# A change to a kernel

A Trainium2 kernel in raw Bass. Each change is traced through the code before it is run; then its result is given, and at the end why.

## The inputs

From the reference program:

~~~python
D_MODEL = 1024
BATCH = 1
SEQ = 512
DEPTH = 2
HEAD_DIM = 64
N_Q_HEADS = 8
N_KV_HEADS = 2
ATTN_WIDTH = N_Q_HEADS * HEAD_DIM
KV_WIDTH = N_KV_HEADS * HEAD_DIM
LRU_HEADS = 4
LRU_WIDTH = LRU_HEADS * HEAD_DIM
CONV_GROUPS = 4
CONV_WIDTH = CONV_GROUPS * HEAD_DIM
MIX_WIDTH = ATTN_WIDTH + LRU_WIDTH + CONV_WIDTH
IN_SPLITS = (ATTN_WIDTH, KV_WIDTH, KV_WIDTH, LRU_WIDTH, LRU_WIDTH, CONV_WIDTH, CONV_WIDTH, CONV_WIDTH)
IN_PROJ_WIDTH = sum(IN_SPLITS)
WINDOW = 128
BLOCK = 128
LRU_CONV_K = 4
SHORT_CONV_K = 3
LRU_C = 8.0
D_FF = ((8 * D_MODEL // 3 + 127) // 128) * 128
N_SUBLAYERS = 3
N_MOD = 3 * N_SUBLAYERS
EPS = 1e-6
NEG_INF = -1e30
GRID_W = 64
CTX_LEN = 256
N_MIXERS = 4
QBLOCK = 128
ROPE_BASE = 10000.0
LN_EPS = 1e-5
RMS_EPS = 1e-6
NEG_INF_2 = -1e30
DEEPNORM_ALPHA = (2.0 * DEPTH) ** 0.25
DEEPNORM_BETA = (8.0 * DEPTH) ** -0.25
MLA_HEADS = 16
MLA_NOPE_DIM = 64
MLA_ROPE_DIM = 32
MLA_V_DIM = 64
MLA_Q_LORA = 384
MLA_KV_LORA = 256
NA_HEADS = 16
NA_ROWS = 8
def setup_inputs(seed=0):
    out = dict(first_inputs(seed))
    for name, value in second_inputs(seed + 1).items():
        if name != "x":
            out[name + "_2"] = value
    return out
def setup_inputs(seed=0):
    import zlib
    import numpy as np
    out = dict(_drawn_inputs(seed))
    spreads = {}
    factors = {'attn_sinks': 2.971,
     'lru_gate_a_b': 8.0,
     'lru_gate_x_b': 8.0,
     'g_final': 2.831,
     'ctx_2': 5.454,
     'ada_b_2': 8.0,
     'ffn_conv_b_2': 37.583,
     'mla_q_norm_2': 8.0,
     'mla_kv_norm_2': 8.0,
     'mla_w_qb_2': 4.497,
     'na_rpb_2': 64.0}
    for name, (base, spread) in spreads.items():
        noise = np.random.default_rng([zlib.crc32(name.encode()), seed]).standard_normal(out[name].shape)
        drawn = base * np.exp(spread * noise) if base else spread * noise
        out[name] = jnp.asarray(drawn.astype(out[name].dtype))
    for name, factor in factors.items():
        out[name] = (out[name] * factor).astype(out[name].dtype)
    return out
~~~

## The kernel

This version passes the check below. Parts that the changes do not touch are left out, as marked.

~~~python
import numpy as np
import concourse.bass as bass
from concourse import mybir
F32 = mybir.dt.float32
F32R = mybir.dt.float32r
ACT = mybir.ActivationFunctionType
ALU = mybir.AluOpType
AX_X = mybir.AxisListType.X
ds = bass.ds
P = 128
D = 1024
S = 512
C = 256
KD = D // P
DEPTH = 2
FF = 2816
FC = FF // P
HALVES = ((0, 12), (12, FC - 12))
GP = 256
# ... lines 20 to 30 left out
PROLOGUE = 8
Q32 = 32
SUM_SLOTS = 6
T = C + S
NH = 16
PER = 4
# ... lines 37 to 39 left out
ROWS = S // GRID
# ... lines 41 to 44 left out
        self.at = {}
# ... lines 46 to 52 left out
        self.eng, self.sem, self.n = eng, sem, 0
    def step(self, ins):
        ins.then_inc(self.sem, 1)
        self.n = self.n + 1
        return self.n
    def wait(self, value):
        self.eng.wait_ge(self.sem, value)
# ... lines 60 to 102 left out
def gu_step(w, half, norm_first, gemv, conv=None, N=S, ctx=False):
    k0, n = HALVES[half]
    wp = weight_panels(w)
    return dict(kind="gu", iters=n // 2, shapes=[(KD, 2 * P)] * 2, n=n, wait_h=norm_first, gemv=gemv, conv=conv, k0=k0, N=N, ctx=ctx,
                dma=lambda i, j: [(None, wp[:, :, ds((j if conv is None else 1 - j) * FF + k0 * P + (i * 2 if j else i) * (P if j else 2 * P), 2 * P)])],
                totals=dict(g_read=n // 2, product=n // 2, hid_hi=n // 2, hid_lo=n // 2,
                            g_affine=n // 2 if conv is not None else 0, g_conv=n // 2 if conv is not None else 0,
                            u_affine=n // 2 if conv is not None else 0))
SUMS = {None: {}, "ln": {}, "square": dict(squared=KD, square_summed=1), "mean": dict(mean_summed=1)}
# ... lines 112 to 115 left out
    return dict(squared=KD - n, pre_summed=1)
def dn_step(w, half, gate, gemv, N=S, ctx=False, sums=None):
    k0, nk = HALVES[half]
    wp = weight_panels(w)
    return dict(kind="dn", iters=KD // 2, shapes=[(nk, P)] * 2, nk=nk, gate=gate, gemv=gemv, N=N, ctx=ctx, sums=sums,
                dma=lambda i, j: [(None, wp[:, k0:k0 + nk, ds(j * P + i * (2 * P), P)])],
                totals=dict(down0=KD // 2, down1=KD // 2, **(squares_before_tail(1) if sums == "square" else SUMS[sums])))
def proj_step(dma, gate, gemvs=(), ctx_gate=None, sums=None, order=tuple(range(KD))):
    return dict(kind="proj", iters=2, shapes=[(KD, 2 * P)] * 2, gate=gate, gemvs=list(gemvs), ctx_gate=ctx_gate, sums=sums, order=order, N=S, ctx=False,
                dma=dma, totals=dict(proj0=2, proj1=2, **(squares_before_tail(2) if sums == "square" else SUMS[sums])))
# ... lines 126 to 129 left out
def plan_block2(a, col, last_dn):
    steps = []
# ... lines 132 to 164 left out
def mla_in_step(a):
# ... lines 166 to 171 left out
    return dict(kind="mla_in", iters=1, shapes=[(KD, hi - lo) for lo, hi in spans] + [(KD, P)],
                dma=dma,
                totals=dict(low_out=4, low_sq=5, low_sum=2, low_dev=2, low_full=5, low_hi=5, low_lo=5,
                            pe_rot=1, pe_key=1, rope_in=48))
def mla_step(a):
# ... lines 177 to 186 left out
    return dict(kind="mla", iters=n, shapes=[(3, PER * DQ), (2, PER * P)], dma=dma,
                totals=dict(fill_made=11 * n, fill_out=11 * n, q_rot=n,
# ... lines 189 to 194 left out
def na_step(a):
    w = weight_panels(a["na_w_qkv_2"][0])
    def dma(i, j):
        kind, n = NA_PANELS[j]
# ... lines 199 to 202 left out
    return dict(kind="na", iters=1, shapes=[(KD, 2 * P)] * len(NA_PANELS), dma=dma,
                totals=dict(fill_made=na_made(32), fill_out=33, bias_in0=PER // 2 * n * 16 * ROWS, bias_in1=PER // 2 * n * 16 * ROWS,
# ... lines 205 to 222 left out
    kind, n = part[0], part[1]
# ... lines 224 to 227 left out
    return sum(1 for m in range(f + 1) if not na_ends(na_parts(m)[-1]))
def norm_step(mode, A, B=None, N=S, ctx=False, dst="h", then=None, fused=False):
    tot = {}
    if mode != "mod_h":
        tot.update(deviation=1)
    if mode == "ln_x":
        tot.update(centred=KD)
# ... lines 235 to 238 left out
    if mode in ("rms_x", "ln_x"):
        tot.update(x_new=KD)
    if mode in ("rms_h", "mod_h") or then:
        tot.update(h_full=KD, h_hi=KD, h_ready=KD)
    return dict(kind="norm", mode=mode, A=A, B=B, N=N, ctx=ctx, dst=dst, then=then, fused=fused, totals=tot)
def rms_step(then, tail, mods, g=None):
# ... lines 245 to 247 left out
        tot.update(half_used=1, half_added=1, squared=2 * n, square_summed=2)
    if g is not None:
        tot.update(x_new=KD)
    return dict(kind="rms", then=then, tail=tail, mods=mods, g=g, totals=tot)
def ln_step(tail, A, B, then):
# ... lines 253 to 255 left out
        tot.update(ctx_used=1)
    return dict(kind="ln", tail=tail, A=A, B=B, then=then, totals=tot)
def end_step(tail, A, B):
    return dict(kind="end", tail=tail, A=A, B=B,
                totals=dict(half_used=1, half_added=1, mean_summed=2, centred=2 * KD, squared=2 * KD, square_summed=2, deviation=2, r_made=2, r_spread=2,
                            x_scaled=2 * KD, x_new=2 * KD, o_tr=4, o_out=4))
# ... lines 262 to 269 stand in the diff
        gn = lambda s: col["g_norm"] + (l * 3 + s) * KD
        w_gu, w_dn = (a["w_ffn1_gu"][l], a["w_ffn2_gu"][l]), (a["w_ffn1_down"][l], a["w_ffn2_down"][l])
        free = [(8, 14, 18, 23), (55, 61, 65, 70)][l]
        before = steps[-1] if l else None
        steps += [rms_step((m(1), m(0)), before, mods_step(l * MOD_PANELS + 8, m(0), m(2), plus=[(m(1), gn(0))])),
# ... lines 275 to 301 left out
def mixer_step(a, l, gemvs):
# ... lines 303 to 314 left out
    return dict(kind="mixer", iters=1, shapes=[(KD, 2 * P)] * 8, dma=dma, l=l, gemvs=list(gemvs), w=a["w_in"][l],
                totals=dict(in_evac=13, mix_fill=5, lconv=2, gates_mm=2, gates_r=2, gates_i=2, lru_t=1, lru_m=1, lru_q=1, lru_a=1, lru_s=1, v_turned=1, v_in=1,
# ... lines 317 to 327 left out
def build(nc, a, out):
    rows = vector_rows(a)
    col, at = {}, 0
    for name, ap in rows:
        col[name] = at
        at += ap.shape[0]
    n_rows = at
    row_tiles = -(-n_rows // P)
    assert row_tiles == 7 and col["ada_b"] == col["b_mod"] + 2 * G_ADA
    PLAN = plan_block1(a, col)
    PLAN = PLAN + plan_block2(a, col, PLAN[-1])
    n_panels, n_gemvs, n_groups, raw_count = 0, 0, 0, [0, 0]
    for st in PLAN:
# ... lines 341 to 357 left out
    streams = [st for st in PLAN if st["shapes"]]
    for st, following in zip(streams, streams[1:] + [None]):
        st["following"] = following
    for before, st in zip(PLAN, PLAN[1:]):
        st["pre"] = before if before["kind"] in ("rms", "ln") else None
    totals = Counts()
    for st in PLAN:
# ... lines 365 to 368 left out
    place = [0]
    def sb(name, shape, dt=F32, at=None):
        size = 4 * int(np.prod(shape[1:]))
        off = place[0] if at is None else at
        if at is None:
            place[0] += -(-size // 32) * 32
        assert base + off + size <= nc.sbuf_usable_end, (name, base + off + size, nc.sbuf_usable_end)
        return nc.alloc_sbuf_tensor_at(name, shape, dt, offset=base + off)
    x = sb("x", [P, KD * S])
    hc_at = place[0]
    hc = sb("hc", [P, KD * C])
    h_at = place[0]
# ... lines 381 to 386 left out
    g_raw = sb("g_raw", [P, 2, KD, GP])
    acc = sb("acc", [P, 2, GP])
    hid = place[0]
    hid_hi = sb("hid_hi", [P, 12 * S], F32R)
    hid_lo = sb("hid_lo", [P, 12 * S], F32R)
    tmp = place[0]
    gate_t = sb("gate_t", [P, 2, S])
    prod_t = sb("prod_t", [P, 2, S])
    squares = sb("squares", [P, 8, S], at=tmp)
    unit_t = sb("unit_t", [P, 2, S])
    full_t = sb("full_t", [P, 2, S])
    rstd = sb("rstd", [P, S])
    modc = sb("modc", [P, MOD_COLS])
    colv = sb("colv", [P, row_tiles * P])
    c_col = sb("c_col", [P, 3 * KD])
    ident = sb("ident", [P, P])
    mean_m = sb("mean_m", [P, P])
    eps = sb("eps", [P, 2])
    spare = place[0]
# ... lines 406 to 411 stand in the diff
    mk = sb("mk", [P, S], at=hid + 8192)
    mv = sb("mv", [P, 4, P], at=hid + 10240)
    lx = sb("lx", [P, 2, S], at=hid + 12288)
    lg = sb("lg", [P, 2, S], at=hid + 16384)
    sbt = sb("sbt", [P, 2, S], at=tmp + 8192)
    sct = sb("sct", [P, 2, S], at=tmp + 4096)
    sxt = sb("sxt", [P, 2, S], at=hid + 28672)
# ... lines 419 to 467 left out
    sums_t = sb("sums_t", [P, 2 * SUM_SLOTS, 2, 2, 4], at=spare + 12288 + 512 + 384 + 4 * Q32)
# ... lines 469 to 478 left out
    bias_w = (sb("bias_w0", [P, 2, ROWS, WIDE], at=tmp), sb("bias_w1", [P, 2, ROWS, WIDE], at=tmp + 12288))
    na_mask = sb("na_mask", [P, 3, KC_], at=tmp + 3072)
    table = sb("table", [8 * 15, 2, 64], at=spare)
    wide = nc.dram_tensor("bias_rows", [QC, NH * 15 * WIDE], F32, kind="Internal").ap()
    ps_all = nc.alloc_psum_tensor("ps_all", [P, 8, S], F32)
    ps_g, ps_u, ps_d = ps_all[:, 0:2, :], ps_all[:, 2:4, :], ps_all[:, 4:6, :]
# ... lines 485 to 495 stand in the diff
    def whole(g, i):
# ... lines 497 to 502 stand in the diff
        return mq[:, k, :] if k < 4 else lt[:, k - 4, :] if k < 6 else sxt[:, k - 6, :]
# ... lines 504 to 547 left out
    def _(sp):
        def load_panel(st, i, j):
            parts = st["dma"](i, j)
            if not (st["p0"] == 0 and isinstance(i, int) and i == 0 and j < 2):
                sp.wait_ge(sem["w_split_lo"], number(st, i, j) - 1)
            for where, ap in parts:
                dst = w_view(raw, j % 2, st["shapes"][j])
                if where and where[0] == "cols":
                    dst = dst[:, :, where[1]:where[1] + where[2]]
                elif where and where[0] == "k":
                    dst = dst[where[3]:where[4], where[1]:where[2], :]
                sp.dma_start(dst, ap).then_inc(sem[f"raw_in{j % 2}"], 16)
        def gemv_ap(g, i=0):
            g, i = whole(g, i)
            g = G_ORDER[g]
            if g < G_ADA:
                l, w = g // MOD_PANELS, a["w_mod"]
                off = (g % MOD_PANELS) * GP
            else:
# ... lines 567 to 578 stand in the diff
            sp.wait_ge(sem["table_zero"], 1)
            for t in range(2):
# ... lines 581 to 585 left out
                    sp.dma_start(wide[q, t * 120 * WIDE:(t + 1) * 120 * WIDE].rearrange("(m n) -> m n", n=WIDE), table[:, t, 15 - q:15 - q + WIDE]).then_inc(sem["wide_in"], 16)
        early = None
# ... lines 588 to 601 stand in the diff
                    load_panel(st, 0, n)
                sp.wait_ge(sem["down1"], b["down1"])
                sp.dma_start(alibi[:, :, :], a["k_alibi"]).then_inc(sem["misc_in"], 16)
                sp.dma_start(sinks, a["attn_sinks"][l:l + 1, :].broadcast_to([P, NQ])).then_inc(sem["misc_in"], 16)
                for m, name in enumerate(("lru_gate_a_w", "lru_gate_x_w")):
                    for h in range(4):
                        q = HD * (h % 2)
                        sp.wait_ge(sem["consts"], 4)
# ... lines 610 to 612 left out
                for j, n in ((2, 0), (3, 1), (4, None), (5, 2), (6, None), (7, 3), (None, 4)):
                    if j is not None:
# ... lines 615 to 621 stand in the diff
                    load_panel(st, 0, j)
                sp.wait_ge(sem["h_ready"], b["h_ready"])
# ... lines 624 to 626 left out
            elif st["kind"] == "na":
# ... lines 628 to 660 left out
                load_panel(early, 0, 1)
            elif st["shapes"] and st["kind"] in ("gu", "dn", "proj", "mla"):
                def one(i, g, loaded=False):
                    for j in range(0 if loaded else len(st["shapes"])):
                        load_panel(st, i, j)
                    gemvs = half_of(st["gemvs"], i) if st["kind"] == "proj" else ()
# ... lines 667 to 679 stand in the diff
                    one(1, None)
                    continue
                if st.get("gemv") is not None and G_ORDER[st["gemv"]] == G_ADA:
                    for i in range(st["iters"]):
                        one(i, st["gemv"])
                    continue
                start = 0
                if st["p0"] == 0:
                    one(0, st.get("gemv"), True)
                    start = 1
                with sp.Fori(start, st["iters"]) as i:
# ... lines 691 to 697 stand in the diff
        b = PLAN[-1]["base"]
        for t in range(4):
# ... lines 700 to 704 left out
    def _(pool):
        pool.memset(mean_m[:, :], 1.0 / D).then_inc(sem["consts"], 1)
        pool.memset(eps[:, 0:1], EPS_RMS).then_inc(sem["consts"], 1)
        pool.memset(eps[:, 1:2], EPS_LN).then_inc(sem["consts"], 1)
        pool.memset(gate_w[:, :, :, :], 0.0).then_inc(sem["consts"], 1)
# ... lines 710 to 728 left out
        def h_low(b, n, k, N, full, to):
            hi, lo = to
# ... lines 731 to 735 left out
        for st in PLAN:
# ... lines 737 to 742 left out
            elif st["kind"] == "mixer":
                for j in range(7):
                    split_lo(ahead(st, 0, j, True))
                for n, k in enumerate(MIX_ORDER):
                    pool.wait_ge(sem["h_hi"], b["h_hi"] + n + 1)
                    hi, lo = mix_rows(k)
# ... lines 749 to 800 left out
    def rms_act(st, b, act, split_hi_part):
        tail = st["tail"]
        def square(h):
# ... lines 804 to 806 left out
            else:
                act.wait_ge(sem[f"{name}1"], b[f"{name}1"])
# ... lines 809 to 815 stand in the diff
            act.wait_ge(sem["h_full"], b["h_full"] + n + 1)
# ... lines 817 to 828 stand in the diff
            if tail and n == 1:
                square(1)
            if tail and n == 2:
                deviation(1)
            if tail and n in (3, 6):
                split_hi_part(follow, n // 6)
    def ln_act(st, b, act, split_hi):
        tail = st["tail"]
        square_of = squares.rearrange("p k n -> p (k n)")
        def square(n):
            h, k = n // KD, n % KD
            act.wait_ge(sem["centred"], b["centred"] + n + 1)
            nc.scalar.activation(square_of[:, half(k, h)], x[:, half(k, h)], ACT.Square).then_inc(sem["squared"], 1)
        def deviation(h):
            act.wait_ge(sem["square_summed"], b["square_summed"] + h + 1)
            nc.scalar.activation(dev_col[:, 2 * h:2 * h + 2], ln_stats[h][:, 0:2], ACT.Sqrt, bias=eps[:, 1:2]).then_inc(sem["deviation"], 1)
        def high(n):
            h, k = n // KD, n % KD
            act.wait_ge(sem["h_full"], b["h_full"] + n + 1)
            nc.scalar.activation(h_hi[:, half(k, h)], scaled[:, n % 2, :], ACT.Identity, bias=lbs_col[:, k:k + 1]).then_inc(sem["h_hi"], 1)
# ... lines 849 to 866 left out
    def end_act(st, b, act):
        square_of = squares.rearrange("p k n -> p (k n)")
        c_b = st["B"]
        def square(n):
            h, k = n // KD, n % KD
            act.wait_ge(sem["centred"], b["centred"] + n + 1)
            nc.scalar.activation(square_of[:, half(k, h)], x[:, half(k, h)], ACT.Square).then_inc(sem["squared"], 1)
        def deviation(h):
            act.wait_ge(sem["square_summed"], b["square_summed"] + h + 1)
            nc.scalar.activation(dev_col[:, 2 * h:2 * h + 2], ln_stats[h][:, 0:2], ACT.Sqrt, bias=eps[:, 1:2]).then_inc(sem["deviation"], 1)
# ... lines 877 to 1004 left out
        def deviation(n):
            act.wait_ge(sem["low_sum"], b["low_sum"] + n + 1)
            pair = ((ps_g[:, 1, :], ps_s[:, 0:C]), (ps_u[:, 1, :], ps_mod[:, 0:C]))[n]
            for o, i_ in zip((low_rstd[n][:, C:T], low_rstd[n][:, 0:C]), pair):
                ins = nc.scalar.activation(o, i_, ACT.Sqrt, scale=float(D) / (LQ, LKV)[n], bias=eps[:, 0:1])
            ins.then_inc(sem["low_dev"], 1)
# ... lines 1011 to 1119 left out
    def na_act(st, b, act, split_hi):
        permuted = dict(j=GRID // QC, q=QC)
        def fill_out(f, bank):
            parts = na_parts(f)
# ... lines 1124 to 1189 left out
    def _(act):
        ch = Chain(act, sem["act_chain"])
# ... lines 1192 to 1204 left out
        def split_hi(target):
            if target is None:
                return
            st, i, j = target
            if in_parts(st):
                split_first(target)
                split_second(target)
                return
            act.wait_ge(sem[f"raw_in{j % 2}"], raw_need(st, i, j))
            if not (st["p0"] == 0 and isinstance(i, int) and i == 0 and j < 2):
                act.wait_ge(sem["panel_used"], number(st, i, j) - 1)
            nc.scalar.activation(w_view(w_hi, j % 2, st["shapes"][j]), w_view(raw, j % 2, st["shapes"][j]),
                                 ACT.Copy).then_inc(sem["w_split_hi"], 1)
# ... lines 1218 to 1226 left out
        def norm_squares(st, k):
# ... lines 1228 to 1230 left out
            nc.scalar.activation(squares[:, k, 0:N], buf[:, k * N:(k + 1) * N], ACT.Square).then_inc(sem["squared"], 1)
        def norm_deviation(st):
            b, N = st["base"], st["N"]
            act.wait_ge(sem["square_summed"], b["square_summed"] + 1)
            nc.scalar.activation(rstd[:, 0:N], ps_s[:, 0:N], ACT.Sqrt, bias=eps[:, 1:2]).then_inc(sem["deviation"], 1)
# ... lines 1236 to 1238 left out
            nc.scalar.activation(dst_of(st)[0][:, k * N:(k + 1) * N], full_t[:, k % 2, 0:N], ACT.Copy).then_inc(sem["h_hi"], 1)
        for st in PLAN:
# ... lines 1241 to 1260 stand in the diff
                    act.wait_ge(sem["hc_tr"], k + 1)
                    nc.scalar.activation(hc[:, k * C:(k + 1) * C], ps_u[:, k % 2, 0:C], ACT.Copy).then_inc(sem["hc_in"], 1)
            elif st["kind"] == "norm":
                buf, N = src(st)
                if st["mode"] != "mod_h":
                    if "squared" in st["totals"]:
                        for n in ("x_in", "down0", "down1", "proj0", "proj1", "x_new"):
# ... lines 1268 to 1271 left out
                        for k in range(KD):
                            if st["mode"] == "ln_x":
                                act.wait_ge(sem["centred"], b["centred"] + k + 1)
                            nc.scalar.activation(squares[:, k, 0:N], buf[:, k * N:(k + 1) * N], ACT.Square).then_inc(sem["squared"], 1)
                        act.wait_ge(sem["square_summed"], b["square_summed"] + 1)
                    else:
                        act.wait_ge(sem["square_summed"], b["square_summed"])
                    e = eps[:, 1:2] if st["mode"] == "ln_x" else eps[:, 0:1]
                    act.wait_ge(sem["consts"], 4)
                    nc.scalar.activation(rstd[:, 0:N], ps_s[:, 0:N], ACT.Sqrt, bias=e).then_inc(sem["deviation"], 1)
# ... lines 1282 to 1291 left out
            elif st["kind"] == "gu":
# ... lines 1293 to 1299 left out
                def one(i, last):
# ... lines 1301 to 1315 left out
                    else:
                        wc, bc = st["conv"]
                        for c in range(2):
                            cc = st["k0"] + i * 2 + c
                            ins = nc.scalar.activation(gate_t[:, c, 0:N], ps_g[:, c, 0:N], ACT.Identity,
                                                       scale=colv[:, ds(wc + 2 * FC + st["k0"] + FC + c + i * 2, 1)], bias=colv[:, ds(bc + FC + st["k0"] + c + i * 2, 1)])
# ... lines 1322 to 1327 left out
                        for c in range(2):
                            ins = nc.scalar.activation(prod_t[:, c, 0:N], ps_u[:, c, 0:N], ACT.Identity,
                                                       scale=colv[:, ds(wc + 2 * FC + st["k0"] + c + i * 2, 1)], bias=colv[:, ds(bc + st["k0"] + c + i * 2, 1)])
# ... lines 1331 to 1365 left out
                                nc.scalar.activation(squares.rearrange("p k n -> p (k n)")[:, w], v[:, w], ACT.Square).then_inc(sem["squared"], 1)
# ... lines 1367 to 1389 left out
        gemvs = st["gemvs"]
# ... lines 1391 to 1669 left out
    def na_pe(st, b, pe, triple, sum_squares):
        p0 = st["p0"]
        def fill(f, bank):
            parts = na_parts(f)
            if parts is None:
                return
            for m, part in enumerate(parts):
# ... lines 1677 to 1680 left out
                for k in range(KD):
                    x_in = [t[:, k * S:(k + 1) * S] for t in (h_hi, h_lo)]
                    c_in = [t[:, k * C:(k + 1) * C] for t in (ch_hi, ch_lo)]
# ... lines 1684 to 1762 left out
                weigh(u - 1)
        weigh(NA_ALL - 1)
# ... lines 1765 to 1779 stand in the diff
                if b["deviation"]:
                    pe.wait_ge(sem["deviation"], b["deviation"])
            for j in range(2):
                if st["sums"] == "mean":
                    pe.wait_ge(sem[f"{name}{j}"], b[f"{name}{j}"] + i + 1)
                for c in range(per):
                    k = j * per + c
                    if st["sums"] == "square":
                        pe.wait_ge(sem["squared"], b["squared"] + i * (2 * per) + k + 1)
# ... lines 1789 to 1791 left out
            if last:
                ins.then_inc(sem["square_summed" if st["sums"] == "square" else "mean_summed"], 1)
# ... lines 1794 to 1801 left out
        def sum_squares(st):
            b, N = st["base"], st["N"]
            for k in range(KD):
                pe.wait_ge(sem["squared"], b["squared"] + k + 1)
                ins = nc.tensor.matmul(ps_s[:, 0:N], mean_m[:, :], squares[:, k, 0:N], start=(k == 0), stop=(k == KD - 1))
            ins.then_inc(sem["square_summed"], 1)
        def sum_half(st, h):
# ... lines 1809 to 1812 left out
            for m, k in enumerate([0] + ks):
                if m:
                    pe.wait_ge(sem["squared"], b["squared"] + h * len(ks) + m)
# ... lines 1816 to 1818 left out
            ins.then_inc(sem["square_summed"], 1)
        def spread_half(st, h):
            pe.wait_ge(sem["r_made"], st["base"]["r_made"] + h + 1)
            for t in (2 * h, 2 * h + 1):
                ins = nc.tensor.matmul(stats[h][:, (t - 2 * h) * P:(t - 2 * h + 1) * P], r_col[:, t:t + 1].broadcast_to([P, P]), ident[:, :], start=True, stop=True)
            ins.then_inc(sem["r_spread"], 1)
# ... lines 1825 to 1832 stand in the diff
            name = tail_name(tail)
            pe.wait_ge(sem[f"{name}1"], b[f"{name}1"] - 1)
# ... lines 1835 to 1857 left out
        def ln_pe(st):
# ... lines 1859 to 1864 left out
            pe.wait_ge(sem["deviation"], b["deviation"])
# ... lines 1866 to 1906 left out
            pe.wait_ge(sem["deviation"], b["deviation"])
# ... lines 1908 to 1940 left out
        def ln_squares(st, h):
            b = st["base"]
            pe.wait_ge(sem["squared"], b["squared"] + (h + 1) * KD)
# ... lines 1944 to 1950 left out
            ins.then_inc(sem["square_summed"], 1)
        def ln_spread(st, h):
            pe.wait_ge(sem["r_made"], st["base"]["r_made"] + h + 1)
# ... lines 1954 to 1956 left out
        def first_panel(st, banks, j=0):
# ... lines 1958 to 1960 left out
            for h in range(2):
                for k in range(KD):
# ... lines 1963 to 1981 left out
                    if pre["tail"] and st["kind"] != "mla_in" and n == 4:
                        spread_half(pre, 1)
# ... lines 1984 to 1988 left out
        pe.wait_ge(sem["consts"], 4)
# ... lines 1990 to 2025 stand in the diff
                for k in range(KD):
                    if k >= 2:
                        pe.wait_ge(sem["hc_in"], k - 1)
                    for t in range(2):
                        ins = nc.tensor.transpose(ps_u[:, k % 2, t * P:(t + 1) * P], c_rows[:, t, k * P:(k + 1) * P], ident[:, :])
# ... lines 2031 to 2173 left out
        dve.wait_ge(sem["gemv_reduced"], st["need"])
        for lo, hi, bias in st["spans"]:
# ... lines 2176 to 2185 left out
    def rms_dve(st, b, dve, ch):
        V = nc.vector
        tail = st["tail"]
        scale, shift = st["then"]
# ... lines 2190 to 2199 left out
        def turn_over(h):
            dve.wait_ge(sem["deviation"], b["deviation"] + h + 1)
            V.reciprocal(r_col[:, 2 * h:2 * h + 2], dev_col[:, 2 * h:2 * h + 2]).then_inc(sem["r_made"], 1)
        def full(n):
# ... lines 2204 to 2211 left out
            V.scalar_tensor_tensor(scaled[:, n % 2, :], x[:, half(k, h)], s_, stats[h][:, 0:HT], ALU.mult, ALU.mult).then_inc(sem["h_full"], 1)
# ... lines 2213 to 2221 left out
        if st["g"] is not None:
            ch.link(V.tensor_tensor(gs_col, modc[:, scale:scale + KD], colv[:, st["g"]:st["g"] + KD], ALU.mult))
# ... lines 2224 to 2232 stand in the diff
            low_part(n - 1)
            if tail and n == 1:
                add_half(1)
            if tail and n == 4:
                turn_over(1)
# ... lines 2238 to 2245 left out
    def ln_dve(st, b, dve, ch):
        V = nc.vector
        tail = st["tail"]
        scale, shift = (modc[:, c0:c0 + KD] for c0 in st["then"])
# ... lines 2250 to 2267 left out
        def turn_over(h):
            dve.wait_ge(sem["deviation"], b["deviation"] + h + 1)
            V.reciprocal(r_col[:, 2 * h:2 * h + 2], dev_col[:, 2 * h:2 * h + 2]).then_inc(sem["r_made"], 1)
# ... lines 2271 to 2310 left out
    def end_dve(st, b, dve, ch):
        V = nc.vector
        tail = st["tail"]
# ... lines 2314 to 2327 left out
        def turn_over(h):
            dve.wait_ge(sem["deviation"], b["deviation"] + h + 1)
            V.reciprocal(r_col[:, 2 * h:2 * h + 2], dev_col[:, 2 * h:2 * h + 2]).then_inc(sem["r_made"], 1)
        def scale(n):
            h, k = n // KD, n % KD
            if k == 0:
                dve.wait_ge(sem["squared"], b["squared"] + (h + 1) * KD)
# ... lines 2335 to 2358 left out
        dve.wait_ge(sem["squared"], b["squared"] + k + 1)
        ins = nc.vector.tensor_tensor(squares[:, 0, :], squares[:, 0, :], squares[:, k, :], ALU.add)
# ... lines 2361 to 2564 left out
    def na_dve(st, b, dve, ch):
        V = nc.vector
        s_ = lambda n, t: stat[:, 8 * (n % 2) + 2 * t:8 * (n % 2) + 2 * t + 2]
        def most(n):
# ... lines 2569 to 2575 left out
            V.tensor_reduce(s_(n, 1), pair, AX_X, ALU.max, negate=True).then_inc(sem["s_max"], 1)
# ... lines 2577 to 2596 left out
    def _(dve):
        ch = Chain(dve, sem["dve_chain"])
# ... lines 2599 to 2606 stand in the diff
            seen = []
            for t in range(16 if two else 8):
                k = t // 2 if two else t
                cc = (KD * (1 + t % 2) if two else 0) + k
                s, o, w = c_col[:, cc:cc + 1], acc[:, t % 2, :], g_raw[:, slot, k, :]
                if t >= 2:
                    ch.wait(seen[t - 2])
                    ins = nc.vector.scalar_tensor_tensor(o, w, s, o, ALU.mult, ALU.add)
                else:
# ... lines 2616 to 2624 stand in the diff
            for k in range(KD):
                v = buf[:, k * N:(k + 1) * N]
                nc.vector.tensor_tensor(v, v, ps_s[:, 0:N], ALU.subtract).then_inc(sem["centred"], 1)
        def turn_deviation(st):
            N = st["N"]
            dve.wait_ge(sem["deviation"], st["base"]["deviation"] + 1)
            ch.link(nc.vector.reciprocal(rstd[:, 0:N], rstd[:, 0:N]))
        def inner_new(st, k):
# ... lines 2633 to 2636 left out
            nc.vector.tensor_scalar(v, unit, at(colv, st["A"]), at(colv, st["B"]), ALU.mult, ALU.add).then_inc(sem["x_new"], 1)
# ... lines 2638 to 2646 left out
        n_gemv = [0, 0]
        for st in PLAN:
            b = st["base"]
# ... lines 2650 to 2664 stand in the diff
                rms_dve(st, b, dve, ch)
            elif kind == "ln":
# ... lines 2667 to 2669 left out
            elif kind == "norm":
# ... lines 2671 to 2673 left out
                A = lambda k: cols_of[:, st["A"] + k:st["A"] + k + 1]
                B = lambda k: cols_of[:, st["B"] + k:st["B"] + k + 1]
# ... lines 2676 to 2680 left out
                if mode != "mod_h":
                    dve.wait_ge(sem["deviation"], b["deviation"] + 1)
                    ch.link(nc.vector.reciprocal(rstd[:, 0:N], rstd[:, 0:N]))
                for k in range(KD):
# ... lines 2685 to 2692 left out
                    if "h_full" in st["totals"]:
                        if b["h_ready"] + k >= 2:
                            dve.wait_ge(sem["h_ready"], b["h_ready"] + k - 1)
                        scale, shift, given = A(k), None if st["B"] is None else B(k), unit
                        if st["then"]:
                            dve.wait_ge(sem["x_new"], b["x_new"] + k + 1)
                            scale, shift = (modc[:, c0 + k:c0 + k + 1] for c0 in st["then"])
                            given = v
                        nc.vector.tensor_scalar(full_t[:, k % 2, 0:N], given, scale, shift, ALU.mult, ALU.add).then_inc(sem["h_full"], 1)
# ... lines 2702 to 2866 left out
~~~

## The check

Each version is built for the chip and then run in the instruction-level simulator with its race detector on. The run must end, and the outputs must be finite and agree with the reference within bounds. A version can fail by a data race, a semaphore race, a deadlock, NaN or inf, wrong values, a read of memory that it has not written, or a refusal by the build. The simulator fills memory that was never written with NaN and refuses most reads of bytes that still belong to an earlier tile.

## Change 1, to the kernel above

~~~diff
--- before.py
+++ after.py
@@ -262,8 +262,7 @@
 def mods_step(need, lo, hi, plus=(), half=()):
     return dict(kind="mods", need=need, spans=[(lo, hi, lo)] if isinstance(lo, int) else lo, plus=plus, half=half, totals={})
 def plan_block1(a, col):
-    steps = [dict(kind="load", totals=dict(row_tile=7, row_col=7, x_tr=KD, x_in=KD, c_act=1, squared=KD, square_summed=2)),
-             dict(kind="prologue", gemvs=range(PROLOGUE), totals={})]
+    steps = [dict(kind="prologue", gemvs=range(PROLOGUE), totals=dict(c_turned=1, row_tile=7, row_col=7, x_tr=KD, x_in=KD, c_act=1, rows_squared=4, vector_done=PROLOGUE // 2 - 1))]
     M = 2 * MOD_PANELS
     for l in range(DEPTH):
         m = lambda k: l * M + k * KD
@@ -406,6 +405,11 @@
     r_sb = sb("r_sb", [P, S], at=spare + 8192)
     row_in = sb("row_in", [P, row_tiles, P], at=hid)
     x_rows = sb("x_rows", [P, 4, D], at=hid + 4096)
+    g_first = [g_raw[:, n, :, :] for n in range(2)]
+    g_first += [sb(f"g_first_{n}", [P, KD, GP], at=hid + 20480 + 8192 * n)[:, :, :] for n in range(3)]
+    g_first += [sb(f"g_first_{n + 3}", [P, KD, GP], at=tmp + 8192 * n)[:, :, :] for n in range(3)]
+    row_squares = sb("row_squares", [P, D], at=h_at + 4 * KD * S)
+    c_in = sb("c_in", [3 * KD, P], at=h_at + 4 * KD * S + 4 * D)
     c_rows = sb("c_rows", [P, 2, D], at=g_raw_at + 8192)
     x_out = sb("x_out", [P, 4, D], at=hid)
     mq = sb("mq", [P, 4, S], at=hid)
@@ -485,11 +489,12 @@
     scaled = ps_all[:, 2:4, 0:HT]
     stats = ps_all[:, 7, :], ps_all[:, 5, :]
     dev_col, r_col, gs_col, ga_col = rstd[:, 0:4], rstd[:, 4:8], rstd[:, 8:8 + KD], rstd[:, 8 + KD:8 + 2 * KD]
+    row_sums = rstd[:, 36:40]
     lgs_col, lga_col, lbs_col, lgb_col = (small[:, 128 + n * KD:128 + (n + 1) * KD] for n in range(4))
     ln_stats = ps_all[:, 5, :], ps_all[:, 7, :]
     ps_mod, ps_s = ps_all[:, 6, :], ps_all[:, 7, :]
     names = sorted(set(totals.at) | {"raw_in0", "raw_in1", "w_split_hi", "w_split_lo", "panel_used",
-                                     "gemv_in0", "gemv_in1", "gemv_done", "gemv_reduced", "fold_made", "rows_in", "const_in", "x_rows_in", "c_rows_in",
+                                     "gemv_in0", "gemv_in1", *(f"first_in{n}" for n in range(PROLOGUE)), "c_in", "gemv_done", "gemv_reduced", "fold_made", "rows_in", "const_in", "x_rows_in", "c_rows_in",
                                      "consts", "act_chain", "dve_chain", "pool_chain", "stored", "table_in", "table_zero", "wide_in",
                                      "part_used", "w_part_hi", "w_part_lo"})
     sem = {n: nc.alloc_semaphore(n) for n in names}
@@ -497,6 +502,8 @@
         return (g + i, 0) if isinstance(i, int) else (g, i)
     def group_of(st, g):
         return st["group0"] + (0 if st.get("gemv") is not None else list(st["gemvs"]).index(g))
+    def sum_place(st, g):
+        return g if st["kind"] == "prologue" else SUM_SLOTS * (group_of(st, g) % 2)
     def gemv_slot(st, g):
         return (g - st["gemvs"][0] + (0 if st["order"] is MIX_ORDER else 1)) % 2
     def mixed(k):
@@ -567,12 +574,15 @@
                 l, w = (g - G_ADA) // ADA_PANELS, a["ada_w_2"]
                 off = ((g - G_ADA) % ADA_PANELS) * GP
             return weight_panels(w[l])[:, :, ds(off + i * GP, GP)]
-        for t in range(row_tiles):
-            for name, ap in rows:
-                lo, hi = max(col[name], t * P), min(col[name] + ap.shape[0], (t + 1) * P)
-                if lo < hi:
-                    sp.dma_start(row_in[lo - t * P:hi - t * P, t, :], ap[lo - col[name]:hi - col[name], :]).then_inc(sem["rows_in"], 16)
+        for name, ap in rows[:3]:
+            sp.dma_start(c_in[col[name]:col[name] + KD, :], ap).then_inc(sem["c_in"], 16)
         sp.dma_start(ident[:, :], a["k_ident"]).then_inc(sem["const_in"], 16)
+        def load_rows():
+            for t in range(row_tiles):
+                for name, ap in rows:
+                    lo, hi = max(col[name], t * P), min(col[name] + ap.shape[0], (t + 1) * P)
+                    if lo < hi:
+                        sp.dma_start(row_in[lo - t * P:hi - t * P, t, :], ap[lo - col[name]:hi - col[name], :]).then_inc(sem["rows_in"], 16)
         def load_tokens(name, dst, sem_name):
             sp.dma_start(dst[:, :, :], a[name][0].rearrange("(t p) n -> p t n", p=P)).then_inc(sem[sem_name], 16)
         def load_biases():
@@ -588,14 +598,14 @@
         for st in PLAN:
             b = st["base"]
             if st["kind"] == "prologue":
-                for n, g in enumerate(st["gemvs"]):
-                    if g >= 1:
-                        sp.wait_ge(sem["gemv_done"], max(g - 1, 0) if n else g)
-                    sp.dma_start(g_raw[:, n % 2, :, :], gemv_ap(g)).then_inc(sem[f"gemv_in{n % 2}"], 16)
-                    if g == 0:
-                        load_tokens("x", x_rows, "x_rows_in")
-                    if g in (3, 5):
-                        load_panel(streams[0], 0, g // 4)
+                load_tokens("x", x_rows, "x_rows_in")
+                for g in st["gemvs"]:
+                    sp.dma_start(g_first[g], gemv_ap(g)).then_inc(sem[f"first_in{g}"], 16)
+                    if g == 1:
+                        load_rows()
+                    if g == 3:
+                        load_panel(streams[0], 0, 0)
+                load_panel(streams[0], 0, 1)
             elif st["kind"] == "mixer":
                 l = st["l"]
                 for n in range(2):
@@ -615,7 +625,7 @@
                         load_panel(st, 0, j)
                     if n is not None and n < len(st["gemvs"]):
                         g = st["gemvs"][n]
-                        sp.wait_ge(sem["gemv_done"], g)
+                        sp.wait_ge(sem["gemv_done"], g - PROLOGUE + 1)
                         sp.dma_start(g_raw[:, 0, :, :], gemv_ap(g)).then_inc(sem["gemv_in0"], 16)
             elif st["kind"] == "mla_in":
                 for j in range(4):
@@ -667,13 +677,13 @@
                     for n, gg in enumerate(gemvs):
                         slot = gemv_slot(st, gg)
                         if st["order"] is MIX_ORDER and gg == st["gemvs"][0]:
-                            sp.wait_ge(sem["gemv_done"], gg)
+                            sp.wait_ge(sem["gemv_done"], gg - PROLOGUE + 1)
                         else:
                             sp.wait_ge(sem["h_ready"], b["h_ready"])
-                            sp.wait_ge(sem["gemv_done"], gg - 1)
+                            sp.wait_ge(sem["gemv_done"], gg - PROLOGUE)
                         sp.dma_start(g_raw[:, slot, :, :], gemv_ap(gg)).then_inc(sem[f"gemv_in{slot}"], 16)
                     if g is not None:
-                        sp.wait_ge(sem["gemv_done"], g + i)
+                        sp.wait_ge(sem["gemv_done"], g - PROLOGUE + 1 + i)
                         sp.dma_start(g_raw[:, 0, :, :], gemv_ap(g, i)).then_inc(sem["gemv_in0"], 16)
                 if st["kind"] == "proj":
                     one(0, None, st is early)
@@ -691,7 +701,7 @@
                     one(i, st.get("gemv"))
                 if st["p0"] == 0:
                     load_biases()
-                    sp.wait_ge(sem["gemv_done"], PROLOGUE)
+                    sp.wait_ge(sem["gemv_reduced"], PROLOGUE)
                     load_tokens("ctx_2", c_rows, "c_rows_in")
                 elif st is streams[1]:
                     spread_biases()
@@ -809,7 +819,7 @@
             for k in tail_of(tail):
                 nc.scalar.activation(squares.rearrange("p k n -> p (k n)")[:, half(k, h)], x[:, half(k, h)], ACT.Square).then_inc(sem["squared"], 1)
         def deviation(h):
-            act.wait_ge(sem["square_summed"], b["square_summed"] + (h + 1 if tail else 0))
+            act.wait_ge(sem["square_summed"], b["square_summed"] + h + 1)
             nc.scalar.activation(dev_col[:, 2 * h:2 * h + 2], stats[h][:, 0:2], ACT.Sqrt, bias=eps[:, 0:1]).then_inc(sem["deviation"], 1)
         def high(n):
             h, k = n // KD, n % KD
@@ -817,12 +827,10 @@
             c0 = st["then"][1] + k
             nc.scalar.activation(h_hi[:, half(k, h)], scaled[:, n % 2, :], ACT.Identity, bias=modc[:, c0:c0 + 1]).then_inc(sem["h_hi"], 1)
         act.wait_ge(sem["consts"], 4)
-        nc.scalar.activation(rstd[:, 32:33], eps[:, 0:1], ACT.Sqrt)
         if tail:
+            nc.scalar.activation(rstd[:, 32:33], eps[:, 0:1], ACT.Sqrt)
             square(0)
-        deviation(0)
-        if not tail:
-            deviation(1)
+            deviation(0)
         follow = tail and ahead(tail, tail["iters"] - 1, 1, True)
         for n in range(2 * KD):
             high(n)
@@ -1241,20 +1249,28 @@
             b = st["base"]
             if st.get("inside"):
                 continue
-            if st["kind"] == "load":
+            if st["kind"] == "prologue":
+                act.wait_ge(sem["c_turned"], 1)
+                nc.scalar.activation(c_col[:, :], ps_u[:, 0, 0:3 * KD], ACT.Silu).then_inc(sem["c_act"], 1)
+                def x_copy(k):
+                    act.wait_ge(sem["x_tr"], k + 1)
+                    nc.scalar.activation(x[:, k * S:(k + 1) * S], ps_g[:, k % 2, :], ACT.Copy).then_inc(sem["x_in"], 1)
+                act.wait_ge(sem["x_rows_in"], 16)
+                for k in range(4):
+                    nc.scalar.activation(row_squares[:, :], x_rows[:, k, :], ACT.Square, accum_out=row_sums[:, k:k + 1]).then_inc(sem["rows_squared"], 1)
+                    act.wait_ge(sem["rows_squared"], k + 1)
+                    x_copy(k)
                 for t in range(row_tiles):
                     act.wait_ge(sem["row_tile"], t + 1)
                     n = min(P, n_rows - t * P)
                     nc.scalar.activation(colv[:, t * P:t * P + n], ps_d[:, t % 2, 0:n], ACT.Copy).then_inc(sem["row_col"], 1)
-                act.wait_ge(sem["row_col"], row_tiles)
-                nc.scalar.activation(c_col[:, :], colv[:, 0:3 * KD], ACT.Silu).then_inc(sem["c_act"], 1)
-                for k in range(KD):
-                    act.wait_ge(sem["x_tr"], k + 1)
-                    nc.scalar.activation(x[:, k * S:(k + 1) * S], ps_g[:, k % 2, :], ACT.Copy).then_inc(sem["x_in"], 1)
-                act.wait_ge(sem["x_in"], KD)
-                for k in range(KD):
-                    nc.scalar.activation(squares[:, k, :], x[:, k * S:(k + 1) * S], ACT.Square).then_inc(sem["squared"], 1)
-                split_hi((streams[0], 0, 0))
+                for k in range(4, KD):
+                    x_copy(k)
+                    if k == 6:
+                        split_hi((streams[0], 0, 0))
+                act.wait_ge(sem["consts"], 4)
+                for h in range(2):
+                    nc.scalar.activation(dev_col[:, 2 * h:2 * h + 2], row_sums[:, 2 * h:2 * h + 2], ACT.Sqrt, bias=eps[:, 0:1], scale=1.0 / D).then_inc(sem["deviation"], 1)
                 split_hi((streams[0], 0, 1))
             elif st["kind"] == "context":
                 for k in range(KD):
@@ -1765,15 +1781,62 @@
     @block.tensor
     def _(pe):
         def reduce_gemv(st, g, n=1):
+            pe.wait_ge(sem["gemv_done"], g - PROLOGUE + 1 + n)
+            fold_group(st, g, n)
+        def reduce_first(st, g):
+            if g < PROLOGUE - 2:
+                pe.wait_ge(sem["vector_done"], g // 2 + 1)
+            else:
+                pe.wait_ge(sem["gemv_done"], 1)
+            fold_group(st, g, 1)
+        def fold_group(st, g, n):
             group = group_of(st, g)
-            pe.wait_ge(sem["gemv_done"], g + n)
             first, both = G_ORDER[g], G_ORDER[g] >= G_ADA
-            parts = sums_t[:, SUM_SLOTS * (group % 2):SUM_SLOTS * (group % 2) + n, :, :, :]
+            place = sum_place(st, g)
+            parts = sums_t[:, place:place + n, :, :, :]
             outs = [(2 * first, True, both), (CTX_COL + 2 * (first - G_ADA) if both else 2 * first, both, True)]
             for t, (c0, start, stop) in enumerate(outs):
                 for q in range(4):
                     ins = nc.tensor.matmul(ps_mod[q * Q32:(q + 1) * Q32, c0:c0 + 2 * n], fold[:, :], parts[:, :, t, :, q], start=start, stop=stop)
             ins.then_inc(sem["gemv_reduced"], 1)
+        def prologue_pe(st):
+            n_in = sum(1 for t in range(row_tiles) for name, ap in rows
+                       if max(col[name], t * P) < min(col[name] + ap.shape[0], (t + 1) * P))
+            def whole_gemv(g):
+                pe.wait_ge(sem[f"first_in{g}"], 16)
+                for h in range(2):
+                    for k in range(KD):
+                        ins = nc.tensor.matmul(ps_mod[:, 2 * g + h:2 * g + h + 1], g_first[g][:, k, h * P:(h + 1) * P], c_col[:, k:k + 1], start=(k == 0), stop=(k == KD - 1))
+                ins.then_inc(sem["gemv_reduced"], 1)
+            def turn_x(k):
+                if k >= 2:
+                    pe.wait_ge(sem["x_in"], k - 1)
+                for t in range(4):
+                    ins = nc.tensor.transpose(ps_g[:, k % 2, t * P:(t + 1) * P], x_rows[:, t, k * P:(k + 1) * P], ident[:, :])
+                ins.then_inc(sem["x_tr"], 1)
+            pe.wait_ge(sem["const_in"], 16)
+            pe.wait_ge(sem["c_in"], 48)
+            nc.tensor.transpose(ps_u[:, 0, 0:3 * KD], c_in[:, :], ident[0:3 * KD, 0:3 * KD]).then_inc(sem["c_turned"], 1)
+            pe.wait_ge(sem["x_rows_in"], 16)
+            for k in range(4):
+                turn_x(k)
+            pe.wait_ge(sem["c_act"], 1)
+            pe.wait_ge(sem["fold_made"], 1)
+            for n in range(PROLOGUE // 2):
+                reduce_first(st, 2 * n)
+                if n == PROLOGUE // 2 - 1:
+                    for h in range(2):
+                        spread_half(PLAN[1], h)
+                whole_gemv(2 * n + 1)
+                if n == 0:
+                    pe.wait_ge(sem["rows_in"], 16 * n_in)
+                    for t in range(row_tiles):
+                        rows_here = min(P, n_rows - t * P)
+                        if t >= 2:
+                            pe.wait_ge(sem["row_col"], t - 1)
+                        nc.tensor.transpose(ps_d[:, t % 2, 0:rows_here], row_in[0:rows_here, t, :], ident[0:rows_here, 0:rows_here]).then_inc(sem["row_tile"], 1)
+                for k in ((4,), (5, 6), (7,), ())[n]:
+                    turn_x(k)
         def sums_of(st, b, i, name, last=False):
             N, per = st["N"], KD // 2 // st["iters"]
             if isinstance(i, int) and i == 0:
@@ -1825,8 +1888,6 @@
         def rms_pe(st):
             b, tail = st["base"], st["tail"]
             if tail is None:
-                for h in range(2):
-                    spread_half(st, h)
                 return
             last = tail["p0"] + 2 * tail["iters"] - 1
             pe.wait_ge(sem["w_split_lo"], last + 1)
@@ -1990,36 +2051,8 @@
         for st in PLAN:
             b = st["base"]
             kind = st["kind"]
-            if kind == "load":
-                pe.wait_ge(sem["const_in"], 16)
-                n_in = sum(1 for t in range(row_tiles) for name, ap in rows
-                           if max(col[name], t * P) < min(col[name] + ap.shape[0], (t + 1) * P))
-                pe.wait_ge(sem["rows_in"], 16 * n_in)
-                for t in range(row_tiles):
-                    n = min(P, n_rows - t * P)
-                    if t >= 2:
-                        pe.wait_ge(sem["row_col"], t - 1)
-                    nc.tensor.transpose(ps_d[:, t % 2, 0:n], row_in[0:n, t, :], ident[0:n, 0:n]).then_inc(sem["row_tile"], 1)
-            elif kind == "prologue":
-                for n, g in enumerate(st["gemvs"]):
-                    if n == 0:
-                        pe.wait_ge(sem["fold_made"], 1)
-                    reduce_gemv(st, g)
-                    for k in range(2 * n - 2, 2 * n) if 1 <= n <= 4 else ():
-                        if k == 0:
-                            pe.wait_ge(sem["x_rows_in"], 16)
-                        if k >= 2:
-                            pe.wait_ge(sem["x_in"], k - 1)
-                        for t in range(4):
-                            ins = nc.tensor.transpose(ps_g[:, k % 2, t * P:(t + 1) * P], x_rows[:, t, k * P:(k + 1) * P], ident[:, :])
-                        ins.then_inc(sem["x_tr"], 1)
-                    for k in range(3 * n - 15, min(3 * n - 12, KD)) if n >= 5 else ():
-                        pe.wait_ge(sem["squared"], k + 1)
-                        for t in range(4):
-                            ins = nc.tensor.matmul(stats[t // 2][:, t % 2:t % 2 + 1], squares[:, k, t * P:(t + 1) * P], mean_m[:, 0:1],
-                                                   start=(k == 0 and t % 2 == 0), stop=(k == KD - 1 and t % 2 == 1))
-                            if k == KD - 1 and t % 2:
-                                ins.then_inc(sem["square_summed"], 1)
+            if kind == "prologue":
+                prologue_pe(st)
             elif kind == "context":
                 pe.wait_ge(sem["c_rows_in"], 16)
                 pe.wait_ge(sem["product"], b["product"])
@@ -2224,9 +2257,7 @@
             ch.link(V.tensor_scalar(ga_col, colv[:, st["g"]:st["g"] + KD], ALPHA, None, ALU.mult))
         if tail:
             dve.wait_ge(sem["half_added"], b["half_added"] + 1)
-        turn_over(0)
-        if not tail:
-            turn_over(1)
+            turn_over(0)
         full(0)
         for n in range(1, 2 * KD):
             full(n)
@@ -2599,8 +2630,7 @@
         def gemv(st, g, slot, i, count):
             group = group_of(st, g)
             dve.wait_ge(sem[f"gemv_in{slot}"], count)
-            if g:
-                dve.wait_ge(sem["gemv_done"], g + i)
+            dve.wait_ge(sem["gemv_done"], g - PROLOGUE + 1 + i)
             if group >= 2:
                 dve.wait_ge(sem["gemv_reduced"], group - 1)
             two = G_ORDER[g] >= G_ADA
@@ -2616,9 +2646,32 @@
                     ins = nc.vector.tensor_scalar(o, w, s, None, ALU.mult)
                 seen.append(ch.step(ins))
             ch.wait(seen[-1])
-            place = SUM_SLOTS * (group % 2) + i
-            nc.vector.tensor_reduce(sums_t[:, ds(place, 1), :, :, :].rearrange("p o t c q -> p (o t c q)"), acc[:, :, :].rearrange("p t (b n) -> p (t b) n", n=Q32),
-                                    AX_X, ALU.add, apply_transpose=True).then_inc(sem["gemv_done"], 1)
+            add_up(sum_place(st, g) + i).then_inc(sem["gemv_done"], 1)
+        def add_up(place):
+            return nc.vector.tensor_reduce(sums_t[:, ds(place, 1), :, :, :].rearrange("p o t c q -> p (o t c q)"), acc[:, :, :].rearrange("p t (b n) -> p (t b) n", n=Q32),
+                                           AX_X, ALU.add, apply_transpose=True)
+        def turn_first(h):
+            dve.wait_ge(sem["deviation"], h + 1)
+            nc.vector.reciprocal(r_col[:, 2 * h:2 * h + 2], dev_col[:, 2 * h:2 * h + 2]).then_inc(sem["r_made"], 1)
+        def first_gemv(st, g):
+            if g:
+                dve.wait_ge(sem["vector_done"], g // 2)
+            dve.wait_ge(sem[f"first_in{g}"], 16)
+            seen = []
+            for k in range(KD):
+                s, o, w = c_col[:, k:k + 1], acc[:, k % 2, :], g_first[g][:, k, :]
+                if k >= 2:
+                    ch.wait(seen[k - 2])
+                    ins = nc.vector.scalar_tensor_tensor(o, w, s, o, ALU.mult, ALU.add)
+                else:
+                    ins = nc.vector.tensor_scalar(o, w, s, None, ALU.mult)
+                seen.append(ch.step(ins))
+            ch.wait(seen[-1])
+            ins = add_up(sum_place(st, g))
+            if g < PROLOGUE - 2:
+                ins.then_inc(sem["vector_done"], 1)
+            else:
+                ins.then_inc(sem["gemv_done"], 1)
         def centre(st):
             b, (buf, N) = st["base"], src(st)
             dve.wait_ge(sem["mean_summed"], b["mean_summed"] + (0 if st["fused"] else 1))
@@ -2650,15 +2703,16 @@
             kind = st["kind"]
             if st.get("inside"):
                 continue
-            if kind == "load":
+            if kind == "prologue":
                 dve.wait_ge(sem["const_in"], 16)
                 nc.vector.tensor_reduce(fold[:, :], ident.rearrange("p (q n) -> p n q", n=Q32), AX_X, ALU.add).then_inc(sem["fold_made"], 1)
                 dve.wait_ge(sem["c_act"], 1)
                 dve.wait_ge(sem["consts"], 4)
-            elif kind == "prologue":
-                for n, g in enumerate(st["gemvs"]):
-                    n_gemv[n % 2] += 16
-                    gemv(st, g, n % 2, 0, n_gemv[n % 2])
+                for g in range(0, PROLOGUE, 2):
+                    if g == PROLOGUE - 2:
+                        for h in range(2):
+                            turn_first(h)
+                    first_gemv(st, g)
             elif kind == "mods":
                 mods_dve(st, dve, ch)
             elif kind == "rms":
~~~

### Trace

1. The hunks in order:
- `plan_block1`: the "load" step merges into "prologue". New totals are `c_turned`, `rows_squared=4` and `vector_done=3`; `squared` and `square_summed` go.
- SBUF: `g_first` (eight panels), `row_squares`, `c_in`.
- `row_sums = rstd[:, 36:40]`.
- Names: `first_in0..7`, `c_in`. New `sum_place`.
- SP: c rows load first, `load_rows` is deferred, and all eight panels are issued without waits. `gemv_done` thresholds are rebased and the ctx load waits on `gemv_reduced`.
- ACT `rms_act`: `deviation` runs only with a tail.
- ACT prologue: Silu, row squares with `accum_out`, x copies, row copies, deviations, splits.
- PE: `reduce_first`, `fold_group`, `prologue_pe`; the spread moves into the prologue.
- DVE: `turn_over` runs only with a tail; `gemv` is rebased; `add_up`, `turn_first`, `first_gemv` and the prologue loop are new.

2. `gemv_done` counts. `first_gemv` runs for g = 0, 2, 4, 6. Values 0, 2, 4 raise `vector_done` to 3, and g = 6 raises `gemv_done` to 1. The next group is g = 8, where `gemv` waits for `g - PROLOGUE + 1 + i` = 1, which is met. Its PE reduction waits for 1 + n = 7 with n = 6, which is the last of its own increments. The rebase is consistent, and `reduce_first` for g = 6 waits for `gemv_done` 1.

3. `sums_t` slots. The prologue uses slots 0, 2, 4, 6 out of 12. Group 8 starts at slot 0 after `gemv_reduced` 7, which includes g = 6's reduction. Group 9 starts at slot 6 after 8. No slot is overwritten before its fold.

4. `whole_gemv`. Each column runs k = 0..7 with start at k = 0. Start clears the bits of bank 6, but the earlier column is complete by then and its data stays, as the Trainium skill's PSUM page states. Output is [128, 1] fp32 from lhsT [128, 128] and rhs [128, 1]; the operands are legal. Column `2 * g + h` matches the fold's `2 * first` only if `G_ORDER[g] == g` for g < 8, and that table is left out.

5. Does the prologue deadlock? PE turns x 0..3; `turn_x(3)` needs `x_in` 2. ACT copies k after its own square k. PE then needs `c_act`, which ACT raises first. At n = 0 PE transposes seven row tiles and ACT copies them after x 3. `turn_x(4)` needs `x_in` 3, and `turn_x(7)` at n = 2 needs `x_in` 6, which ACT reaches before `split_hi`. The deviations come after x 7, and the DVE turns over only before g = 6, while PE at n = 2 needs only `vector_done` 3 from g = 4. No cycle appears here.

6. Statistics. `row_sums[:, k]` is the square sum of row tile k, and Sqrt with scale 1/1024 and bias eps gives the per-token deviation. `r_col` is broadcast against `ident`, giving r[n] in every partition. The values are the intended ones. ACT waits `rows_squared` k + 1 before it reuses `row_squares`.

7. Placement of the hid panels. `hid_hi` and `hid_lo` take 12 * 512 * 4 = 24576 bytes each, so hid spans 49152. `row_in` takes 3584 from hid, and `x_rows` takes 16384 from 4096, ending at 20480. Three panels of 8 * 256 * 4 = 8192 bytes end at 45056. They fit.

8. Placement of the tmp panels. `g_first_5`, `g_first_6` and `g_first_7` use `at=tmp + 8192 * n` for n = 0, 1, 2. The range is tmp to tmp + 24576. What is allocated there? From `tmp = place[0]`: `gate_t` is 2 * 512 * 4 = 4096 bytes, `prod_t` 4096, `unit_t` 4096 and `full_t` 4096, while `squares` has `at=tmp` and advances nothing. The four scratch buffers end at tmp + 16384. `rstd` therefore lies at tmp + 16384..18432, with `modc` right after it and `colv` (3584 bytes) after that. Panel 7 covers tmp + 16384..24576, so it lies on all of `rstd` and on at least the start of `modc`; how far into the constants it goes depends on `MOD_COLS`, which is not shown. The declarations from `hid` to `spare` are printed without a gap, so no hidden padding moves `rstd`.

9. Is that overlap separated in time? SP runs `for g in st["gemvs"]: sp.dma_start(g_first[g], gemv_ap(g))` with no wait before g = 7. ACT meanwhile executes `accum_out=row_sums[:, k:k + 1]`, at bytes 144..160 of `rstd`, after waiting for `x_rows_in`, `x_tr` and its own count. ACT never waits on `first_in7`. The DMA's write of panel 7 and the accumulator write to the same bytes have no edge in either direction.

10. Does a later wait close it? ACT's `dev_col` writes follow `x_tr` 8, which PE raises at n = 2, after `first_in5` only. PE waits for `first_in7` in `whole_gemv(7)`, after `spread_half` has consumed `r_col`. The DVE's reciprocal into `r_col` is likewise before that wait. PE then reads panel 7's k = 0 rows at bytes 0..1023 of `rstd`, where ACT and the DVE have written `dev_col` and `r_col`. Even with fast DMA the weights would be spoiled. Being later in the SP queue gives no order: the Trainium skill's DMA page says completion is not FIFO and only the full semaphore increment tells that data has landed.

11. The remaining places. `c_in` and `row_squares` lie 16384 and 20480 bytes past `h_at`; the low part comes after ACT's `h_hi`, so those uses end first. The ctx load into slot 1 waits for `gemv_reduced` 8, which covers PE's read of `g_first[1]`. The `row_in` loads are awaited by `16 * n_in`.

12. Weighing. The counters and the flow close, but panel 7 shares bytes with live `rstd`, and with `modc`. On every schedule the DMA write and ACT's `row_sums` write are unordered, early in the prologue, before any output value could be compared. Wrong modulation weights would follow from it too, yet the race is met first. The forecast is a data race on `rstd` between the panel 7 load and ACT's write.

Verdict before the run: it fails with a data race (chance of passing: 3 in 100).

### Result

The version failed with a data race.

~~~text
RaceCondition: Single-core race (core 0)
WRITE(g_first_5_80) without proper synchronization with prior op READ(ident_69) which is PE instruction #17, but this WRITE is only synchronized with PE instructions through #0. The current op is SDMA packets on HWDGE queue of SP (qSPDynamicHW) engines 0,1,2,3,4,5,6,7,8,9,10,11,12,13,14,15 (#38 on engine 0).
Prior Instruction I-7598 :  PE Matmult out=[dt.float32@ps_all_set+896:[[4096, 128], [1, 128]]] in=[dt.float32@ident_69_set:[[128, 128], [1, 128]], dt.float32@x_rows_74_set+3456:[[4096, 128], [1, 128]]] start_tensor_calc=True stop_tensor_calc=True is_transpose=True tile_size=(128, 128) tile_position=(0, 0)  update:S[x_tr]++1
Current Instruction I-203 :  SP DMACopy out=[dt.float32@g_first_5_80_set:[[2048, 128], [256, 8], [1, 256]]] in=[dt.float32@in_w_mod_dram_set+1792:[[9216, 128], [1179648, 8], [1, 256]]] queue=qSPDynamicHW mode=Copy oob_is_err=True cce_op=AluOpType.bypass single_packet=False ant_dge_precooked=True  update:S[first_in7]+=16
~~~

## Trying a fix

Step 8 found this fault: panel 7, allocated as `g_first_5`, covers tmp + 16384..24576. The message shows the overlap running past `rstd` and `modc` to `ident`: its unsynchronised load races PE instruction #17, an x transpose. Panel 7 needs idle bytes; the last 8192 of `h_lo` likely serve.

~~~diff
--- before.py
+++ after.py
@@ -408,5 +408,6 @@
     g_first = [g_raw[:, n, :, :] for n in range(2)]
     g_first += [sb(f"g_first_{n}", [P, KD, GP], at=hid + 20480 + 8192 * n)[:, :, :] for n in range(3)]
-    g_first += [sb(f"g_first_{n + 3}", [P, KD, GP], at=tmp + 8192 * n)[:, :, :] for n in range(3)]
+    g_first += [sb(f"g_first_{n + 3}", [P, KD, GP], at=tmp + 8192 * n)[:, :, :] for n in range(2)]
+    g_first += [sb("g_first_5", [P, KD, GP], at=h_at + 4 * KD * S + 8192)[:, :, :]]
     row_squares = sb("row_squares", [P, D], at=h_at + 4 * KD * S)
     c_in = sb("c_in", [3 * KD, P], at=h_at + 4 * KD * S + 4 * D)
~~~

Panels 5 and 6 end at tmp + 16384, where `rstd` starts. Panel 7 takes h_at + 24576..32768, clear of `c_in`, which ends at h_at + 20992. PE reads it before `gemv_reduced` 8, which the first `mods_step` awaits before normalised values appear. The main risks are a left-out alias or early writer in that likely part of `h_lo`, and a fault that the race hid in the many changed counts. Chance of passing: 83 in 100.

The patched version passed the check.

The pass bears out that the check finds no unordered access to panel 7's new bytes; the patched version was not run on a chip. It cures the fault, adds no wait and gives up no part of the change. That the new bytes are the end of `h_lo` was a guess at left-out lines. The run shows only that they work, and does not prove the name. The printed lines show no other panel to move.

## Why change 1 failed

The deciding rule is that two accesses to shared bytes, at least one of them a write, need an ordering between them. It comes from the check's race detector. The Trainium skill's DMA page adds that a full semaphore count, not queue placement, shows that data has landed. Before the change, the prologue loaded every panel into the two slots of `g_raw`, reusing a slot under `gemv_done` waits, so no panel lay on constants. A chip would be harmed (not run): weights would land on `ident`, used for later transposes, and on `rstd`.

The trace in hindsight. Step 8 decided it: scratch ends at tmp + 16384 and panel 7 runs past it. Steps 9 and 12 picked ACT's write to `row_sums` as the pair, where the message names PE's read, from the same overlap. The result settles step 8's doubt about reach: `modc` padded, plus 3584 for `colv` and 96 for `c_col`, must fit below 6144 bytes, so `modc` takes less than 2464.

False: step 11, "`c_in` and `row_squares` lie 16384 and 20480 bytes past `h_at`". The order is reversed: `row_squares` is at 16384 and `c_in` at 20480. Also false are the names in step 8: the tensors at `tmp + 8192 * n` are named `g_first_3`, `g_first_4` and `g_first_5`, and it is their places in the list `g_first` that are 5, 6 and 7; the addresses of step 8 stand.

Step 11 on the low part rests on left-out lines, and step 4 leaves `G_ORDER` open.

To carry over. When prologue buffers are laid over scratch with `at=`, add up in bytes the advancing allocations from that base and check that each new buffer ends before the first live tensor. If it does not, look for an ordering with every user of the tensors underneath, constants such as `ident` included, and check that no value which the buffer overwrites is still needed.
